# A change to a kernel

A Trainium2 kernel in raw Bass. Each change is traced through the code before it is run; then its result is given, and at the end why.

## The inputs

From the reference program:

~~~python
D_MODEL = 1024
BATCH = 1
SEQ = 1024
DEPTH = 2
N_MIXERS = 2
EPS = 1e-6
A_HEADS = 8
A_HEAD_DIM = D_MODEL // A_HEADS
A_KEY_DIM = A_HEADS * A_HEAD_DIM
A_VAL_DIM = A_HEADS * A_HEAD_DIM
A_QKV_DIM = 2 * A_KEY_DIM + A_VAL_DIM
A_IN_DIM = A_QKV_DIM + A_VAL_DIM + 2 * A_HEADS
CONV_WIDTH = 4
CHUNK = 64
B_HEADS = 8
B_HEAD_DIM = D_MODEL // B_HEADS
B_WIDTH = B_HEADS * B_HEAD_DIM
B_IN_DIM = 4 * B_WIDTH
Q_BLOCK = 128
N_A_LAYERS = (DEPTH + 1) // 2
N_B_LAYERS = DEPTH // 2
kernel_name = 'hybrid_gated_deltanet_stick_breaking'
_drawn_inputs = setup_inputs
def setup_inputs(seed: int = 0) -> dict:
    key = jax.random.key(seed)
    ks = jax.random.split(key, 14)
    f32 = jnp.float32
    x = jax.random.normal(ks[0], (BATCH, SEQ, D_MODEL), f32)
    norm_w = 1.0 + 0.02 * jax.random.normal(ks[1], (DEPTH, D_MODEL), f32)
    a_w_in = jax.random.normal(ks[2], (N_A_LAYERS, D_MODEL, A_IN_DIM), f32) * D_MODEL ** -0.5
    a_conv_w = jax.random.normal(ks[3], (N_A_LAYERS, CONV_WIDTH, A_QKV_DIM), f32) * CONV_WIDTH ** -0.5
    a_a_log = jnp.log(jax.random.uniform(ks[4], (N_A_LAYERS, A_HEADS), f32, 1.0, 16.0))
    dt = jnp.exp(jax.random.uniform(ks[5], (N_A_LAYERS, A_HEADS), f32, np.log(1e-3), np.log(1e-1)))
    a_dt_bias = dt + jnp.log(-jnp.expm1(-dt))
    a_o_norm = 1.0 + 0.02 * jax.random.normal(ks[6], (N_A_LAYERS, A_HEAD_DIM), f32)
    a_w_out = jax.random.normal(ks[7], (N_A_LAYERS, A_VAL_DIM, D_MODEL), f32) * A_VAL_DIM ** -0.5
    b_w_in = jax.random.normal(ks[8], (N_B_LAYERS, D_MODEL, B_IN_DIM), f32) * D_MODEL ** -0.5
    b_w_out = jax.random.normal(ks[9], (N_B_LAYERS, B_WIDTH, D_MODEL), f32) * B_WIDTH ** -0.5
    final_norm_w = 1.0 + 0.02 * jax.random.normal(ks[10], (D_MODEL,), f32)
    return {'x': x, 'norm_w': norm_w, 'a_w_in': a_w_in, 'a_conv_w': a_conv_w, 'a_a_log': a_a_log,
            'a_dt_bias': a_dt_bias, 'a_o_norm': a_o_norm, 'a_w_out': a_w_out,
            'b_w_in': b_w_in, 'b_w_out': b_w_out, 'final_norm_w': final_norm_w}
def setup_inputs(seed=0):
    import zlib
    import numpy as np
    out = dict(_drawn_inputs(seed))
    spreads = {}
    factors = {}
    for name, (base, spread) in spreads.items():
        noise = np.random.default_rng([zlib.crc32(name.encode()), seed]).standard_normal(out[name].shape)
        drawn = base * np.exp(spread * noise) if base else spread * noise
        out[name] = __import__('jax').numpy.asarray(drawn.astype(out[name].dtype))
    for name, factor in factors.items():
        out[name] = (out[name] * factor).astype(out[name].dtype)
    return out
~~~

## The kernel

This version passes the check below. Parts that the changes do not touch are left out, as marked.

~~~python
from contextlib import ExitStack
from math import log
import concourse.bass as bass
from concourse import mybir
ALU = mybir.AluOpType
ACT = mybir.ActivationFunctionType
F32 = mybir.dt.float32
F32R = mybir.dt.float32r
P = 128
D = 1024
T = 1024
KB = D // P
NC = T // P
H = 8
HALF = 512
MMS = 3 * KB
# ... lines 17 to 19 left out
FIRST_LEVEL = 4
# ... lines 21 to 27 left out
SLOT_FILL = (6, 9, 10, 8, 2, 8, 10, 11, 11, 11, 11, 11, 10, 8, 6, 6, 8, 6, 6, 8, 6, 6, 6, 8)
FILL_6 = (12,) * 8 + (0, 9, 9, 9, 10, 8, 6, 6, 8, 6, 6, 8, 6, 6, 6, 9)
FILL_7 = (7,) * 16 + (8,) * 8
EARLY = 6
HOME = 5
# ... lines 33 to 38 stand in the diff
    def wait(self, eng, rnd, n):
        eng.wait_ge(self.handle, (rnd + self.credit) * self.per + n)
def build(nc, x, norm_w, a_w_in, a_conv_w, a_a_log, a_dt_bias, a_o_norm, a_w_out,
          b_w_in, b_w_out, final_norm_w, out):
    V, A, G, PE = nc.vector, nc.scalar, nc.gpsimd, nc.tensor
    resid = nc.dram_tensor("resid", (2, KB - HOME, P, T), F32).ap()
    o_rows = nc.dram_tensor("o_rows", (EARLY, P, T), F32).ap()
# ... lines 46 to 50 left out
    wbo_v = b_w_out[0].rearrange("(k p) n -> p k n", p=P)
    with ExitStack() as ctx:
        def sb(name, shape, dt=F32, stack=ctx):
            return stack.enter_context(nc.sbuf_tensor(name, shape, dt))
        def sem(name):
            return ctx.enter_context(nc.semaphore(name))
        psum = ctx.enter_context(nc.psum_tensor("psum", [P, 8, HALF], F32))
        u_hi = sb("u_hi", [P, KB, T], F32R)
# ... lines 59 to 61 left out
        u_lo = sb("u_lo", [P, KB, T], F32R)
        home = sb("home", [P, HOME, T])
        w_raw = sb("w_raw", [P, 2, KB, P])
        w_hi = sb("w_hi", [P, 2, KB, P], F32R)
        w_lo = sb("w_lo", [P, 2, KB, P], F32R)
# ... lines 67 to 75 left out
        late = sb("late", [P, KB - HOME, T], stack=late_mem)
        def xT(cb):
            return home[:, cb, :] if cb < HOME else late[:, cb - HOME, :]
# ... lines 79 to 119 left out
        after = sb("after", [P, P], F32R, delta_mem)
# ... lines 121 to 153 left out
        o_all = sa("o_all", [P, H, T])
        attn_mem.close()
        def sig(name, per, credit=0):
            return Signal(sem(name), per, credit)
        phase = sem("phase")
        x_in = [sem(f"x_in{i}") for i in range(KB)]
        par_in, row_in, fin_in = sem("par_in"), sem("row_in"), sem("fin_in")
        w_in = [sem(f"w_in{i}") for i in range(2)]
        hi_done, lo_done = sem("hi_done"), sem("lo_done")
        proj_ready, proj_taken = sem("proj_ready"), sem("proj_taken")
# ... lines 164 to 169 stand in the diff
        cols_ready, cols_done = sem("cols_ready"), sem("cols_done")
        xt_ready = sem("xt_ready")
        xt_act, xt_dve = sem("xt_act"), sem("xt_dve")
        sq_done, acc_done = sig("sq_done", KB), sig("acc_done", KB - 1)
        nsum_ready, nln_done, nrs_done = sem("nsum_ready"), sem("nln_done"), sem("nrs_done")
        u_free = sem("u_free")
        rst_ready, rst_done = sem("rst_ready"), sem("rst_done")
        logit_done = sem("logit_done")
        masks_done, graw_hi = sem("masks_done"), sem("graw_hi")
        gate_pe, gate_dve, gate_act = sem("gate_pe"), sem("gate_dve"), sem("gate_act")
        fin_ready, fin_sum, fin_ln, fin_rs, fin_done = (sem(f"fin_{n}") for n in ("ready", "sum", "ln", "rs", "done"))
# ... lines 181 to 206 left out
        small_const = sem("small_const")
# ... lines 208 to 238 left out
        bo_done = sig("bo_done", 2, 1)
# ... lines 240 to 246 left out
        LAST = 4 * (OUT_B + 2)
        GATES = (-1, 3)
        B_COLS = (0, D, 3 * D, 2 * D)
        B_COLS = (0, D, 3 * D, 2 * D)
        SEQ = ["gate"] + [(part, h) for h in range(2) for part in "qkv"]
# ... lines 252 to 269 stand in the diff
                return t[:, slot].rearrange("p (k c) m -> p k (c m)", k=2)
            return t[:, slot, 0:heads_of(key)]
        def load_w(eng, key, src):
            n = NUMBER[key]
            if n >= 2:
                eng.wait_ge(lo_done, n - 1)
            eng.dma_start(tiles(w_raw, key), src).then_inc(w_in[n % 2], 16)
        def split_hi(key):
            n = NUMBER[key]
            A.wait_ge(w_in[n % 2], (n // 2 + 1) * 16)
            if n >= 2:
                A.wait_ge(proj_ready, FREED[SEQ[n - 2]])
            A.activation(tiles(w_hi, key), tiles(w_raw, key), ACT.Copy).then_inc(hi_done, 1)
        def split_lo(key):
            G.wait_ge(hi_done, NUMBER[key] + 1)
            G.tensor_tensor(tiles(w_lo, key), tiles(w_raw, key), tiles(w_hi, key).bitcast(F32),
# ... lines 286 to 293 stand in the diff
                if by_k:
                    k, half, part = m // 6, m % 6 // 3, m % 3
                else:
                    half, k, part = m // (3 * ks), m % (3 * ks) // 3, m % 3
                if m == 0:
                    PE.wait_ge(lo_done, n + 1)
                if k == 0 and part == 0 and n > 0:
# ... lines 301 to 306 stand in the diff
                               (u_hi, u_lo, u_hi)[part][:, k, half * HALF:(half + 1) * HALF],
                               start=k == 0 and part == 0, stop=k == ks - 1 and part == 2)
                if k == ks - 1 and part == 2:
                    mm.then_inc(proj_ready, 1)
                elif key == ("z", H - 1) and half == 1 and part == 2:
                    mm.then_inc(u_free, 1)
        def last_group(i):
            half, cb, key = i // KB, i % KB, ("last", i % KB // 4)
            PE.wait_ge(lo_done, NUMBER[key] + 1)
            PE.wait_ge(proj_taken, LAST_GROUP + i - 1)
            PE.wait_ge(ol_lo, 3 + half)
            c = slice(cb % 4 * P, (cb % 4 + 1) * P)
            for k in range(2):
                for part in range(3):
                    mm = PE.matmul(psum[:, i % 2], tiles((w_hi, w_hi, w_lo)[part], key)[:, k, c],
# ... lines 322 to 327 stand in the diff
        for t in range(H - 2):
            FILLS[t] = ([("z", t)] + [(part, t + 2) for part in "qkv"], 0, in_all(SLOT_FILL))
        ENDING = [("z", H - 2), ("z", H - 1)] + [("early", cb) for cb in range(KB)]
        FILLS[H - 2] = (ENDING, 0, in_all(FILL_6))
        FILLS[H - 1] = (ENDING, sum(FILL_6), [sum(FILL_6) + n for n in in_all(FILL_7)])
        assert FILLS[H - 1][2][-1] == sum(6 * heads_of(key) for key in ENDING)
# ... lines 334 to 336 left out
        def fill(t, s):
            blocks, first, last = fill_range(t, s)
            for key in blocks:
                size = 6 * heads_of(key)
                lo, hi = max(first, 0), min(last, size)
                if lo < hi:
                    products(key, lo, hi)
                first, last = first - size, last - size
        def ended(t, s):
            blocks, first, last = fill_range(t, s)
            ends = []
            for key in blocks:
                size = 6 * heads_of(key)
                for half, end in enumerate((size - 3 if key in BY_K else size // 2, size)):
                    if first < end <= last:
                        ends.append((key, half))
                first, last = first - size, last - size
# ... lines 354 to 356 left out
        def half_range(half):
            return slice(half * HALF, (half + 1) * HALF)
        STEP_AT = [sum(sum(STEP_FILL, ())[:n]) for n in range(4 * NC + 1)]
# ... lines 360 to 382 left out
        def _(sp):
# ... lines 384 to 389 left out
            for cb in range(KB):
                c = slice(cb * P, (cb + 1) * P)
                sp.dma_start(x_stage[:, :, c], x_v[:, :, c]).then_inc(x_in[cb], 16)
                if cb == 0:
                    load_w(sp, "gate", wa_v[:, :, 4 * D - 112:4 * D + 16])
# ... lines 395 to 397 left out
            load_w(sp, ("q", 0), of_a(("q", 0)))
            sp.wait_ge(xt_act, KB)
            sp.wait_ge(xt_dve, KB)
            for k in range(HOME, KB):
                sp.dma_start(resid[0, k - HOME], xT(k)).then_inc(res_out, 16)
            load_w(sp, ("k", 0), of_a(("k", 0)))
            sp.wait_ge(res_out, 16 * (KB - HOME))
# ... lines 405 to 408 left out
            for key in (("v", 0), ("q", 1), ("k", 1)):
                load_w(sp, key, of_a(key))
            def store_o(t, half):
                og_done.wait(sp, t, half + 1)
                sp.dma_start(o_rows[t, :, half_range(half)], o_nrm[:, :]).then_inc(o_out[half], 16)
            def load_next(key):
                load_w(sp, key, wao_v[:, 0:EARLY, key[1] * P:(key[1] + 1) * P] if key[0] == "early" else of_a(key))
            for t in range(-1, H - 2):
                n = NUMBER["v", t + 2]
                load_next(SEQ[n])
                if t >= 1:
                    store_o(t - 1, 1)
                load_next(SEQ[n + 1])
                load_next(SEQ[n + 2])
                if t >= 0:
                    store_o(t, 0)
                load_next(SEQ[n + 3])
            load_next(("early", 1))
            store_o(H - 3, 1)
            load_next(("early", 2))
            for half in range(2):
                sp.wait_ge(o_out[half], 16 * EARLY)
            for k in range(EARLY):
                sp.wait_ge(u_free, k + 1)
                sp.dma_start(o_raw[:, k, :], o_rows[k]).then_inc(o_back[k], 16)
            for cb in range(3, HOME + 1):
                load_next(("early", cb))
            tok_ready.wait(sp, H - 1, 4)
            norm_done.wait(sp, H - 1, 2)
            for k in range(HOME, KB):
                sp.dma_start(xT(k), resid[0, k - HOME]).then_inc(late_in, 16)
            for cb in range(HOME + 1, KB):
                load_next(("early", cb))
            for i in range(2):
                load_w(sp, ("last", i), wao_v[:, EARLY:H, i * HALF:(i + 1) * HALF])
            def of_b(h, b):
                return wb_v[:, :, h * P + B_COLS[b]:(h + 1) * P + B_COLS[b]]
            for b in range(2):
                load_w(sp, ("b", 0, b), of_b(0, b))
            for k in range(HOME, KB):
                sp.wait_ge(proj_taken, LAST_GROUP + KB + k + 1)
                sp.dma_start(resid[1, k - HOME], xT(k)).then_inc(res_out, 16)
            sp.wait_ge(res_out, 32 * (KB - HOME))
            arrive(sp)
            for b in range(2, 4):
                load_w(sp, ("b", 0, b), of_b(0, b))
# ... lines 455 to 470 stand in the diff
            for i in range(4):
                sp.wait_ge(out_done[i], 16 * (NC // 4))
        @block.gpsimd
        def _(pool):
            def select(view, base, channel, pattern, op, fill, n):
                pool.wait_ge(consts, n)
                G.affine_select(out=view, in_=view, compare_op=op, fill=fill, base=base,
                                pattern=pattern, channel_multiplier=channel).then_inc(consts, 1)
            G.memset(ident[:, :], 0.0).then_inc(consts, 1)
            select(ident[:, :], 0, 1, [[-1, P]], ALU.not_equal, 1.0, 1)
            def add_squares(rnd, cb):
                sq_done.wait(pool, rnd, cb + 1)
                if cb >= 2:
                    acc_done.wait(pool, rnd, cb - 1)
                G.tensor_tensor(acc[:, :], acc[:, :], sq[:, cb % 2], ALU.add).then_inc(acc_done.handle, 1)
            n = 2
            for t in (upto[:, :], after_f, level[:, :, :]):
                G.memset(t, 1.0).then_inc(consts, 1)
# ... lines 489 to 492 left out
            def blocks_of(view, size, odd, n):
                pairs = view.shape[1]
                select(view, -size if odd else 0, 1, [[-(2 if odd else 1) * size, pairs]] + [[0, m] for m in view.shape[2:]],
                       ALU.is_ge, 0.0, n)
                select(view, (2 * size if odd else size) - 1, -1,
                       [[(2 if odd else 1) * size, pairs]] + [[0, m] for m in view.shape[2:]], ALU.is_ge, 0.0, n + 1)
            def levels(first, last, n):
                for l in range(first, last):
                    size = 1 << (l + FIRST_LEVEL - 1)
                    view = level[:, l, :].rearrange("p (a b c) -> p a b c", b=2, c=size)
                    blocks_of(view, size, True, n)
                    select(view, 0, 0, [[0, P // (2 * size)], [-1, 2], [0, size]], ALU.is_ge, 0.0, n + 2)
# ... lines 505 to 511 left out
            split_lo("gate")
            for cb in range(1, KB):
                add_squares(0, cb)
                if cb == KB - 2:
                    split_lo(("q", 0))
            arrive(pool)
            all_arrived(pool, 1)
            G.memset(raw[:, :, 0:3], 0.0).then_inc(consts, 1)
            n = levels(1, LEVELS, n + 1)
            G.memset(own_block[:, :], 1.0).then_inc(consts, 1)
            blocks_of(own_block[:, :], SMALL, False, n + 1)
            n += 3
            assert n == CONSTS_A
            pool.wait_ge(consts, CONSTS_A)
            pool.wait_ge(consts_d, 2)
            G.tensor_copy(after[:, :], after_f).then_inc(masks_done, 1)
            G.tensor_copy(ones_r[:, :], ones[:, :]).then_inc(masks_done, 1)
            def decay_sums(h, n):
# ... lines 530 to 532 left out
                G.tensor_tensor(sumT[:, n], upto[:, :].unsqueeze(1).broadcast_to((P, NC, P)),
                                g_parts[:, n].bitcast(F32)[:, h, :].unsqueeze(2).broadcast_to((P, NC, P)),
                                ALU.mult).then_inc(sum_in.handle, 1)
            def level_mask(h, l, g):
# ... lines 537 to 542 left out
                G.tensor_tensor(Lb[:, g], half_of(dec, g), level[:, l:l + 1, :].broadcast_to((P, 4, P)), ALU.mult
                                ).then_inc(lb_done[g].handle, 1)
            def early_lo(k):
                pool.wait_ge(oe_hi, k + 1)
                G.tensor_tensor(u_lo[:, k, :], o_raw[:, k, :], u_hi[:, k, :].bitcast(F32),
                                ALU.subtract).then_inc(oe_lo, 1)
            def prepare(h, s):
                if s == 3:
                    args_ready.wait(pool, h, 3)
                    dT = decT[:, h % 2]
                    G.tensor_tensor(dT, dT, upto[:, :].unsqueeze(1).broadcast_to((P, NC, P)), ALU.mult
                                    ).then_inc(dec_mask.handle, 1)
                for l, at in enumerate((5, 6, LEVEL_AT[1] + 1, LEVEL_AT[2] + 1)):
# ... lines 556 to 560 left out
            split_lo(("k", 0))
            split_lo(("v", 0))
# ... lines 563 to 565 left out
            split_lo(("q", 1))
            split_lo(("k", 1))
            for t in range(-1, H):
                for s in range(SLOTS):
                    if t + 1 < H:
                        prepare(t + 1, s)
                    if t == H - 2 and 8 <= s < 8 + EARLY // 2:
                        for k in (2 * s - 16, 2 * s - 15):
                            early_lo(k)
                    for key in blocks_ended(t, s):
                        split_lo(after_next(key))
            for cb in range(1, KB):
                if cb == KB // 2:
                    split_lo(("b", 0, 0))
                add_squares(1, cb)
            split_lo(("b", 0, 1))
# ... lines 582 to 584 left out
            G.memset(causal[:, :], BIG).then_inc(consts, 1)
            select(causal[:, :], -1, 1, [[-1, P]], ALU.is_ge, -BIG, n + 1)
            def serve_b(h):
                for b in range(4):
                    split_lo(after_next(("b", h, b)))
                    if b == 2:
                        scale_gate(h)
            def scale_gate(h):
                pool.wait_ge(proj_taken, FIRST["b", h, 2] + 2)
                G.tensor_tensor(b_raw[:, 2], b_raw[:, 2], rsb[:, :], ALU.mult).then_inc(gn_done.handle, 1)
            pool.wait_ge(nrs_done, 2)
# ... lines 596 to 605 stand in the diff
                if cb >= 3:
                    acc_done.wait(act, rnd, cb - 2)
                A.activation(acc[:, :] if cb == 0 else sq[:, cb % 2], xT(cb), ACT.Square
                             ).then_inc(sq_done.handle, 1)
            def u_upper(rnd, cb):
                col = NORM_COL + KB * rnd + cb
                A.activation(u_hi[:, cb, :], xT(cb), ACT.Copy, scale=cols[:, col:col + 1]
                             ).then_inc(u_hi_done, 1)
            def inverse_rms(rnd):
                act.wait_ge(nsum_ready, rnd + 1)
                A.activation(rsb[:, :], banks(2), ACT.Ln, bias=eps_d[:, 0:1], scale=1.0 / D).then_inc(nln_done, 1)
                act.wait_ge(nln_done, rnd + 1)
# ... lines 618 to 625 stand in the diff
            A.preload_act_table_set(LN_EXP)
            def transposed(cb):
                if cb % 2 == 0:
                    for half in range(2):
                        act.wait_ge(xt_ready, 2 * cb + half + 1)
                        A.activation(xT(cb)[:, half_range(half)], psum[:, (2 * cb + half) % 6 + 2],
                                     ACT.Copy).then_inc(xt_act, 1)
# ... lines 633 to 636 left out
            for cb in range(KB):
# ... lines 638 to 640 left out
                if cb == 0:
                    split_hi("gate")
                if cb == KB - 2:
                    split_hi(("q", 0))
            act.wait_ge(consts_d, 4)
            act.wait_ge(xt_ready, 2 * KB)
            for half in range(2):
                take("gate", half, gate_T[:, half_range(half)])
            inverse_rms(0)
            arrive(act)
            split_hi(("k", 0))
# ... lines 652 to 663 left out
            A.activation(g_parts[:, 0], graw[:, :, :], ACT.Copy).then_inc(graw_hi, 1)
# ... lines 665 to 670 left out
            def square_kq(h):
                for n, s in enumerate((1, 0)):
# ... lines 673 to 685 left out
            def silu_vz(t):
# ... lines 687 to 689 left out
                if t >= 0:
                    act.wait_ge(proj_taken, FIRST["z", t] + 2)
# ... lines 692 to 712 left out
            def early_hi(k):
                act.wait_ge(o_back[k], 16)
                A.activation(u_hi[:, k, :], o_raw[:, k, :], ACT.Copy).then_inc(oe_hi, 1)
            def recur(t, s):
                n = s // 3
                if s % 3 == 1:
                    vn_ready.wait(act, t, n + 1)
                    A.activation(v_new[:, :], psum[:, 2, P:2 * P], ACT.Copy).then_inc(vn_done.handle, 1)
# ... lines 721 to 726 left out
            def prepare(h, s):
# ... lines 728 to 742 left out
                if s == 3:
                    norm_done.wait(act, h, 1)
                    args_ready.wait(act, h, 3)
                    A.activation(flat(dec), banks(4), ACT.Copy).then_inc(dec_ready.handle, 1)
                if s == LEVEL_AT[1] - 1:
                    qg_done.wait(act, h, 1)
                for l in range(1, LEVELS):
                    if s == LEVEL_AT[l] - 1:
                        for g in range(2):
                            inv_mm[g].wait(act, h, 3 * l - 2)
                            A.activation(inv[:, g], bank(4 + 2 * g), ACT.Copy).then_inc(inv_ev[g].handle, 1)
                    if s == LEVEL_AT[l]:
                        for g in range(2):
                            inv_mm[g].wait(act, h, 3 * l - 1)
                            A.activation(Xs[:, g], bank(4 + 2 * g), ACT.Copy).then_inc(inv_ev[g].handle, 1)
# ... lines 758 to 761 left out
            split_hi(("k", 1))
            for t in range(-1, H):
                for s in range(SLOTS):
# ... lines 765 to 776 left out
                    if t == H - 2 and 8 <= s < 8 + EARLY // 2:
# ... lines 778 to 781 left out
                    for key in blocks_ended(t, s):
                        split_hi(after_next(key))
            norm_scale(H - 1, 1)
            late_hi(H - 1, 1)
            for cb in range(KB):
                if cb == KB // 2:
                    split_hi(("b", 0, 0))
                act.wait_ge(proj_taken, LAST_GROUP + KB + cb + 1)
                if cb == EARLY:
                    act.wait_ge(proj_ready, FREED["last", 1])
                u_upper(1, cb)
                square(1, cb)
            split_hi(("b", 0, 1))
# ... lines 795 to 797 left out
            def take_b(nh, e):
# ... lines 799 to 806 left out
                take(("b", nh, b), half, b_raw[:, b, half_range(half)])
                if half == 1:
                    split_hi(after_next(("b", nh, b)))
# ... lines 810 to 819 left out
            def attend(h, follow):
                fill = Fill(None if not follow else lambda e: take_b(h + 1, e), MMS)
                for s in range(NC):
# ... lines 823 to 830 left out
                    elif follow:
                        softplus(h + 1, s + 2 - NC)
                    if s == 1:
                        gn_done.wait(act, h, 1)
# ... lines 835 to 842 stand in the diff
                softplus(0, s)
# ... lines 844 to 855 stand in the diff
                    act.wait_ge(fin_sum, n)
                A.activation(sq[:, 0], banks(FIN_BANKS[n % 4]), ACT.Square,
                             accum_out=fin_s[:, n, 0:1]).then_inc(fin_sum, 1)
                act.wait_ge(fin_sum, n + 1)
# ... lines 860 to 864 left out
        def _(dve):
            def u_lower(rnd, cb):
                col = NORM_COL + KB * rnd + cb
                dve.wait_ge(u_hi_done, KB * rnd + cb + 1)
# ... lines 869 to 878 stand in the diff
            V.memset(rows[:, :], 0.0).then_inc(consts_d, 1)
            V.memset(ones[:, :], 1.0).then_inc(consts_d, 1)
            V.memset(q_scale[:, :], -0.5 * log(P)).then_inc(consts_d, 1)
            V.memset(eps_d[:, :], EPS).then_inc(consts_d, 1)
            dve.wait_ge(cols_ready, 1)
            V.tensor_copy(cols[:, :], psum[:, 0, 0:P]).then_inc(cols_done, 1)
            def transposed(cb):
                if cb % 2 == 1:
                    for half in range(2):
                        dve.wait_ge(xt_ready, 2 * cb + half + 1)
                        V.tensor_copy(xT(cb)[:, half_range(half)],
# ... lines 890 to 908 left out
            V.tensor_scalar(gtmp[:, 0], gtmp[:, 0], 1.0, None, ALU.add).then_inc(gate_dve, 1)
# ... lines 910 to 913 left out
            V.tensor_tensor(gtmp[:, 1], logits[:, :, H:2 * H],
                            row_a[:, 1:2, :].broadcast_to((P, NC, H)), ALU.add).then_inc(gate_dve, 1)
            dve.wait_ge(gate_act, 5)
            V.scalar_tensor_tensor(out=gtmp[:, 3], in0=gtmp[:, 1], scalar=0.0, in1=gtmp[:, 2],
                                   op0=ALU.max, op1=ALU.add).then_inc(gate_dve, 1)
# ... lines 919 to 924 left out
            V.tensor_tensor(g_parts[:, 1], graw[:, :, :], g_parts[:, 0].bitcast(F32), ALU.subtract
# ... lines 926 to 931 left out
            def conv_tap(h, tap_no):
# ... lines 933 to 935 left out
                if w == 0:
# ... lines 937 to 942 left out
                    dve.wait_ge(proj_taken, FIRST["qkv"[s], h] + 2)
                    V.tensor_scalar(conv[:, s], tap, by, None, ALU.mult).then_inc(convs.handle, 1)
                else:
                    convs.wait(dve, h, tap_no)
                    V.scalar_tensor_tensor(out=conv[:, s], in0=tap, scalar=by, in1=conv[:, s],
                                           op0=ALU.mult, op1=ALU.add).then_inc(convs.handle, 1)
            def take_a(key, half):
                part, h = key
                slot = 0 if part in "qv" or key == ("z", H - 1) else 1
# ... lines 952 to 964 left out
                dve.wait_ge(proj_ready, FIRST[key] + half + 1)
                V.tensor_tensor(raw[:, slot, 3 + half * HALF:3 + (half + 1) * HALF], psum[:, half],
                                rsb[:, half_range(half)], ALU.mult).then_inc(proj_taken, 1)
            def add_output(cb, group, first_late):
                half = (group - FIRST["early", 0]) % 2 if group < LAST_GROUP else (group - LAST_GROUP) // KB
                if cb >= HOME:
                    dve.wait_ge(late_in, first_late)
                dve.wait_ge(proj_ready, group + 1)
                V.tensor_tensor(xT(cb)[:, half_range(half)], psum[:, group % 2], xT(cb)[:, half_range(half)], ALU.add
                                ).then_inc(proj_taken, 1)
# ... lines 975 to 979 left out
            def late_lo(t, half, n):
                dve.wait_ge(ol_hi, n)
                V.tensor_tensor(u_lo[:, t, half_range(half)], o_raw[:, t, half_range(half)],
                                u_hi[:, t, half_range(half)].bitcast(F32), ALU.subtract
                                ).then_inc(ol_lo, 1)
# ... lines 985 to 992 left out
            def norm_o(t, half):
# ... lines 994 to 999 left out
                if t >= EARLY:
                    dve.wait_ge(proj_ready, FIRST["z", H - 1] + 2)
                    dst = o_raw[:, t, half_range(half)]
                V.tensor_tensor(dst, o_nrm[:, :], z_s[:, half_range(half)], ALU.mult).then_inc(og_done.handle, 1)
            def recur(t, s):
# ... lines 1005 to 1011 left out
                if s % 3 == 2 and n < NC - 1:
# ... lines 1013 to 1015 left out
                    else:
                        state_done.wait(dve, t, n)
                        V.scalar_tensor_tensor(out=state[:, (n + 1) % 2], in0=state[:, n % 2],
                                               scalar=gates[:, t, 3, n:n + 1], in1=psum[:, 2, 2 * P:3 * P],
                                               op0=ALU.mult, op1=ALU.add).then_inc(state_done.handle, 1)
# ... lines 1021 to 1045 left out
            def small_blocks(h):
# ... lines 1047 to 1049 left out
                V.tensor_reduce(small_L[:, :, :], flat4(Lb).rearrange("p (n b c) -> p n c b", n=NC, b=BLOCKS),
                                axis=mybir.AxisListType.X, op=ALU.add).then_inc(small_in.handle, 1)
                V.tensor_copy(small_T[:, :, :], own).then_inc(small_in.handle, 1)
                small_in.wait(dve, h, 1)
                V.tensor_tensor(small_L[:, :, :], own, small_L[:, :, :], ALU.subtract).then_inc(small_in.handle, 1)
# ... lines 1055 to 1103 left out
            V.tensor_reduce(own_col[:, :], ident[:, :].rearrange("p (b c) -> p c b", b=BLOCKS),
                            axis=mybir.AxisListType.X, op=ALU.add).then_inc(small_const, 1)
# ... lines 1106 to 1140 left out
            for i in range(2, 2 * KB):
                add_output(i % KB, LAST_GROUP + i, 16 * (KB - HOME))
# ... lines 1143 to 1147 left out
            def scale_qk(h):
                dve.wait_ge(proj_taken, FIRST["b", h, 1] + 2)
# ... lines 1150 to 1162 left out
            def softplus_sum(h, s):
                w, slot, bk = (Q_BLOCKS[s] + 1) * P, s % 2, 2 + 2 * (s % 2)
                soft_c.wait(dve, h, s + 1)
                V.scalar_tensor_tensor(out=soft[:, slot, 0:w], in0=banks(bk)[:, 0:w], scalar=0.0,
                                       in1=soft[:, slot, 0:w], op0=ALU.max, op1=ALU.add
                                       ).then_inc(sp_done.handle, 1)
            def scan(h, s):
                w, slot = (Q_BLOCKS[s] + 1) * P, s % 2
                sp_done.wait(dve, h, s + 1)
                V.tensor_tensor_scan(stick[:, slot, 0:w][:, ::-1], soft[:, slot, 0:w][:, ::-1],
                                     soft[:, slot, 0:w][:, ::-1], 0.0, ALU.add, ALU.bypass
                                     ).then_inc(scan_done.handle, 1)
            def exponent(h, s):
                w, slot, bk = (Q_BLOCKS[s] + 1) * P, s % 2, 2 + 2 * (s % 2)
                scan_done.wait(dve, h, s + 1)
                V.tensor_tensor(stick[:, slot, 0:w], banks(bk)[:, 0:w], stick[:, slot, 0:w],
                                ALU.subtract).then_inc(arg_done.handle, 1)
# ... lines 1180 to 1185 left out
            def gate_out(h, part_no):
                half = 1 - part_no
                t = slice(half * HALF, (half + 1) * HALF)
                dst = o_all[:, h, t] if isinstance(h, int) else \
                    o_all[:, bass.ds(h, 1), t].rearrange("p a t -> p (a t)")
                av_ready.wait(dve, h, (4, 8)[part_no])
                bg_done.wait(dve, h, 1)
                V.tensor_tensor(dst, psum[:, 7], b_g[:, t], ALU.mult).then_inc(bo_done.handle, 1)
            def attend(h, follow):
                for s in range(NC):
                    ahead = (h, s + 1) if s + 1 < NC else (h + 1, 0)
                    there = follow or s + 1 < NC
# ... lines 1198 to 1201 left out
                    elif follow:
# ... lines 1203 to 1209 left out
                        exponent(*ahead)
                    copy_aT(h, s, 1)
                    if s == 0:
                        scale_v(h, 1)
                    if s == 4:
# ... lines 1215 to 1222 stand in the diff
            dve.wait_ge(consts, CONSTS_A + 2)
            scale_qk(0)
            mask(0, 0)
            softplus_sum(0, 0)
            mask(0, 1)
            scan(0, 0)
            exponent(0, 0)
# ... lines 1230 to 1247 stand in the diff
                if n >= 4:
                    dve.wait_ge(out_done[n % 4], 16 * (n // 4))
                V.scalar_tensor_tensor(out=fin_o[:, n % 4], in0=banks(FIN_BANKS[n % 4]), scalar=fin_s[:, n, 1:2],
                                       in1=fin_w[:, :], op0=ALU.mult, op1=ALU.mult).then_inc(fin_done, 1)
        @block.tensor
        def _(pe):
            def block_sum(rnd):
                acc_done.wait(pe, rnd, KB - 1)
                pe.wait_ge(consts_d, 2)
                for half in range(2):
                    mm = PE.matmul(psum[:, 2 + half], ones[:, :], acc[:, half * HALF:(half + 1) * HALF],
                                   start=True, stop=True)
                mm.then_inc(nsum_ready, 1)
            def rms_to_tokens(rnd):
                pe.wait_ge(nrs_done, rnd + 1)
                for n in range(NC):
                    mm = PE.matmul(psum[:, 5, n:n + 1], rsb[:, n * P:(n + 1) * P], ident[:, 0:1],
# ... lines 1265 to 1268 left out
            PE.transpose(psum[:, 0, 0:P], rows[:, :], ident[:, :]).then_inc(cols_ready, 1)
            pe.wait_ge(cols_done, 1)
            for cb in range(KB):
                pe.wait_ge(x_in[cb], 16)
                for half in range(2):
# ... lines 1274 to 1277 left out
                    for i in range(4):
                        mm = PE.transpose(psum[:, n % 6 + 2, i * P:(i + 1) * P],
                                          x_stage[:, 4 * half + i, cb * P:(cb + 1) * P], ident[:, :])
                    mm.then_inc(xt_ready, 1)
                if cb >= 3:
                    products("gate", 6 * (cb - 3), 6 * (cb - 2))
            products("gate", 6 * (KB - 3), 6 * KB)
# ... lines 1285 to 1288 left out
            products(("q", 0), 0, MMS)
            rms_to_tokens(0)
            pe.wait_ge(proj_taken, 2)
            for n in range(NC):
                mm = PE.transpose(gate_bank[:, n, :], gate_T[:, n * P:(n + 1) * P], ident[:, :])
            mm.then_inc(gate_pe, 1)
            products(("q", 0), MMS, 2 * MMS)
# ... lines 1296 to 1301 left out
            for i, m in enumerate((upto, after, ones)):
                dst = psum[:, 4, 64 * i:64 * i + 64]
                if m is after:
                    for n in range(2):
                        mm = PE.matmul(dst, m[:, :], g_parts[:, n].rearrange("p h n -> p (h n)"), start=n == 0, stop=n == 1)
                else:
                    mm = PE.matmul(dst, m[:, :], flat_g, start=True, stop=True)
                mm.then_inc(gate_pe, 1)
            for part in "kv":
                products((part, 0), 0, 2 * MMS)
            def sum_squares_o(t, half):
                osq_done.wait(pe, t, half + 1)
                PE.matmul(psum[:, 5 if half == 0 else 2], ones[:, :], o_sq[:, :], start=True, stop=True
                          ).then_inc(osum_ready.handle, 1)
            def recur(t, s):
                n, c = s // 3, t % 2
                half, quarter = n // 4, slice(n % 4 * P, (n % 4 + 1) * P)
                if s % 3 == 0 and n > 0:
                    state_done.wait(pe, t, n)
                    PE.matmul(psum[:, 2, 0:P], kT[:, c, n, :], state[:, n % 2], start=True, stop=True
# ... lines 1322 to 1443 left out
            products(("b", 0, 0), 0, 36)
            block_sum(1)
            arrive(pe)
            products(("b", 0, 0), 36, 2 * MMS)
            products(("b", 0, 1), 0, 2 * MMS)
            rms_to_tokens(1)
            for b in range(2, 4):
                products(("b", 0, b), 0, 2 * MMS)
            def project(h, first, last):
                for b in range(4):
                    lo, hi = max(first - 2 * MMS * b, 0), min(last - 2 * MMS * b, 2 * MMS)
                    if lo < hi:
                        products(("b", h, b), lo, hi)
            def scores(h, s):
                w, bk, qb = (Q_BLOCKS[s] + 1) * P, 2 + 2 * (s % 2), Q_BLOCKS[s]
                for c in range(0, w, HALF):
                    n = min(HALF, w - c)
                    mm = PE.matmul(psum[:, bk + c // HALF, 0:n], b_q[:, qb * P:(qb + 1) * P],
                                   b_k[:, c:c + n], start=True, stop=True)
                mm.then_inc(sc_ready.handle, 1)
            def transpose_a(h, s, g):
# ... lines 1465 to 1471 left out
                for blk in range(4 * g, 4 * g + n):
                    mm = PE.transpose(psum[:, 6, blk % 4 * P:(blk % 4 + 1) * P],
                                      stick[:, s % 2, blk * P:(blk + 1) * P], ident[:, :])
                mm.then_inc(at_ready.handle, 1)
            def weigh(h, s):
                qb = Q_BLOCKS[s]
                t = slice(qb % 4 * P, (qb % 4 + 1) * P)
                at_done.wait(pe, h, sum(gs <= s for gs, _ in GROUPS))
                if s == 0:
                    vt_done.wait(pe, h, 2)
                elif s == 4:
                    bo_done.wait(pe, h, 1)
                for blk in range(qb + 1):
                    mm = PE.matmul(psum[:, 7, t], b_v[:, blk, :], aT[:, s % 2, blk],
                                   start=blk == 0, stop=blk == qb)
                mm.then_inc(av_ready.handle, 1)
            def transpose_v(h, half):
                if half == 0:
                    pe.wait_ge(proj_taken, FIRST["b", h, 3] + 2)
                    bo_done.wait(pe, h - 1, 2)
                else:
                    vt_done.wait(pe, h, 1)
                for i in range(4):
                    n = 4 * half + i
                    mm = PE.transpose(psum[:, 7, i * P:(i + 1) * P],
                                      b_raw[:, 3, n * P:(n + 1) * P], ident[:, :])
                mm.then_inc(vt_ready.handle, 1)
            def attend(h, follow):
# ... lines 1500 to 1505 stand in the diff
                    elif follow:
                        if s + 2 == NC:
                            bqk_done.wait(pe, h + 1, 2)
# ... lines 1509 to 1529 stand in the diff
                scores(0, s)
            for h in range(H - 1):
                attend(h, True)
# ... lines 1533 to 1540 stand in the diff
            for n in range(NC):
                if n >= 4:
                    pe.wait_ge(fin_done, n - 3)
                for cb in range(KB):
                    mm = PE.transpose(psum[:, FIN_BANKS[n % 4] + cb // 4, cb % 4 * P:(cb % 4 + 1) * P],
                                      xT(cb)[:, n * P:(n + 1) * P], ident[:, :])
# ... lines 1547 to 1563 left out
~~~

## The check

Each version is built for the chip and then run in the instruction-level simulator with its race detector on. The run must end, and the outputs must be finite and agree with the reference within bounds. A version can fail by a data race, a semaphore race, a deadlock, NaN or inf, wrong values, a read of memory that it has not written, or a refusal by the build. The simulator fills memory that was never written with NaN and refuses most reads of bytes that still belong to an earlier tile.

## Change 1, to the kernel above

~~~diff
--- before.py
+++ after.py
@@ -33,6 +33,10 @@
 LATE_AT = {(6, 18): (6, 0), (7, 5): (6, 1), (7, 17): (7, 0)}
 STEP_FILL = ((4, 8, 6, 23), (4, 8, 5, 11), (4, 6, 4, 10), (4, 5, 3, 9), (4, 5, 0, 8), (4, 4, 0, 6),
              (2, 1, 0, 0), (4, 4, 14, 22))
+PRE = 3
+LAST_FILL = ((0, 2, 2, 8), (4, 4, 4, 6), (4, 4, 4, 6), (4, 4, 3, 6), (4, 4, 0, 8), (5, 3, 0, 8), (6, 2, 0, 6),
+             (5, 4, 3, 3))
+SPLIT_AT = {0: (0, 1, 2), 1: (3, 4), 2: (5, 6)}
 class Signal:
     def __init__(self, handle, per, credit=0):
         self.handle, self.per, self.credit = handle, per, credit
@@ -164,6 +168,7 @@
         u_hi_done, u_lo_done = sem("u_hi_done"), sem("u_lo_done")
         res_out, late_in = sem("res_out"), sem("late_in")
         o_out, o_back = [sem(f"o_out{i}") for i in range(2)], [sem(f"o_back{i}") for i in range(EARLY)]
+        ob_hi, ob_lo = sem("ob_hi"), sem("ob_lo")
         oe_hi, oe_lo, ol_hi, ol_lo = sem("oe_hi"), sem("oe_lo"), sem("ol_hi"), sem("ol_lo")
         out_done = [sem(f"out_done{i}") for i in range(4)]
         consts, consts_d, consts_a = sem("consts"), sem("consts_d"), sem("consts_a")
@@ -252,18 +257,19 @@
         for t in range(H):
             SEQ += [("z", t)] + ([(part, t + 2) for part in "qkv"] if t + 2 < H else [])
         SEQ += [("early", cb) for cb in range(KB)] + [("last", i) for i in range(2)]
-        SEQ += [("b", h, b) for h in range(H) for b in range(4)] + [("out", cb) for cb in range(KB)]
+        SEQ += [("b", h, b) for h in range(H) for b in range(4)] + [("pre", cb) for cb in range(PRE)]
+        SEQ += [("out", cb) for cb in range(PRE, KB - 1)] + [("fin", 0), ("out", KB - 1)]
         NUMBER = {key: n for n, key in enumerate(SEQ)}
         FIRST, FREED = {}, {}
         n_groups = 0
         for key in SEQ:
             FIRST[key] = n_groups
-            n_groups += 8 if key[0] == "last" else 2
+            n_groups += 8 if key[0] == "last" else 2 * PRE if key[0] == "fin" else 2
             FREED[key] = n_groups
         FREED["last", 0] -= 4
         LAST_GROUP = FIRST["last", 0]
         def heads_of(key):
-            return EARLY if key[0] == "early" else 2 if key[0] == "last" else KB
+            return {"early": EARLY, "last": 2, "pre": H - 1, "fin": PRE}.get(key[0], KB)
         def tiles(t, key):
             slot = NUMBER[key] % 2
             if key[0] == "last":
@@ -286,8 +292,8 @@
                             ALU.subtract).then_inc(lo_done, 1)
         def after_next(key):
             return SEQ[NUMBER[key] + 2]
-        U_ROUND = {"gate": 0, ("b", 0, 0): 1, ("out", 0): 2}
-        BY_K = ("gate", ("z", H - 1), ("early", 0), ("b", 0, 0), ("out", 0))
+        U_ROUND = {"gate": 0, ("b", 0, 0): 1}
+        BY_K = ("gate", ("z", H - 1), ("early", 0), ("b", 0, 0), ("pre", 0))
         def products(key, first, last):
             n, by_k, ks = NUMBER[key], key in BY_K, heads_of(key)
             for m in range(first, last):
@@ -301,6 +307,10 @@
                     PE.wait_ge(proj_taken, FIRST[key] + half - 1)
                 if key in U_ROUND and half == 0 and part == 0:
                     PE.wait_ge(u_lo_done, KB * U_ROUND[key] + k + 1)
+                if key == ("pre", 0) and half == 0 and part == 0:
+                    PE.wait_ge(ob_lo, k + 1)
+                if key[0] == "out" and k == H - 1 and part == 0:
+                    PE.wait_ge(ol_lo, 5)
                 if key == ("early", 0) and half == 0 and part == 0:
                     PE.wait_ge(oe_lo, k + 1)
                 mm = PE.matmul(psum[:, half], (w_hi, w_hi, w_lo)[part][:, n % 2, k],
@@ -322,6 +332,27 @@
                                    (u_hi, u_lo, u_hi)[part][:, EARLY + k, half * HALF:(half + 1) * HALF],
                                    start=k == 0 and part == 0, stop=k == 1 and part == 2)
             mm.then_inc(proj_ready, 1)
+        def fin_group(i):
+            cb, half, key = i // 2, i % 2, ("fin", 0)
+            PE.wait_ge(lo_done, NUMBER[key] + 1)
+            PE.wait_ge(proj_taken, FIRST[key] + i - 1)
+            for part in range(3):
+                mm = PE.matmul(psum[:, half], tiles((w_hi, w_hi, w_lo)[part], key)[:, cb],
+                               (u_hi, u_lo, u_hi)[part][:, H - 1, half_range(half)], start=part == 0, stop=part == 2)
+            mm.then_inc(proj_ready, 1)
+        PRE_AT = [sum(sum(LAST_FILL, ())[:n]) for n in range(4 * NC + 1)]
+        assert PRE_AT[-1] == PRE * 6 * (H - 1)
+        def pre_products(first, last):
+            for cb in range(PRE):
+                size = 6 * (H - 1)
+                lo, hi = max(first - cb * size, 0), min(last - cb * size, size)
+                if lo < hi:
+                    products(("pre", cb), lo, hi)
+        def pre_ended(s):
+            size = 6 * (H - 1)
+            return [(cb, half) for cb in range(PRE)
+                    for half, end in enumerate((size - 3 if cb == 0 else size // 2, size))
+                    if PRE_AT[4 * s] < cb * size + end <= PRE_AT[4 * s + 4]]
         def in_all(fill):
             return [sum(fill[:s + 1]) for s in range(len(fill))]
         FILLS = {-1: ([(part, 1) for part in "qkv"], 0, [n * 3 // 4 for n in in_all(SLOT_FILL)])}
@@ -455,16 +486,18 @@
             for h in range(1, H):
                 for b in range(4):
                     load_w(sp, ("b", h, b), of_b(h, b))
-            for b in range(2):
-                load_w(sp, ("out", b), wbo_v[:, :, b * P:(b + 1) * P])
+            for cb in range(PRE):
+                load_w(sp, ("pre", cb), wbo_v[:, 0:H - 1, cb * P:(cb + 1) * P])
             arrive(sp)
             all_arrived(sp, 3)
             for k in range(HOME, KB):
                 sp.dma_start(xT(k), resid[1, k - HOME]).then_inc(late_in, 16)
             sp.dma_start(fin_w[:, :], final_norm_w.rearrange("(a n) -> a n", a=1).broadcast_to((P, D))
                          ).then_inc(fin_in, 16)
-            for n in range(2, KB):
-                load_w(sp, ("out", n), wbo_v[:, :, n * P:(n + 1) * P])
+            for cb in range(PRE, KB):
+                if cb == KB - 1:
+                    load_w(sp, ("fin", 0), wbo_v[:, H - 1, 0:PRE * P].rearrange("p (c m) -> p c m", m=P))
+                load_w(sp, ("out", cb), wbo_v[:, :, cb * P:(cb + 1) * P])
             for n in range(NC):
                 sp.wait_ge(fin_done, n + 1)
                 sp.dma_start(out_v[n], fin_o[:, n % 4]).then_inc(out_done[n % 4], 16)
@@ -596,10 +629,16 @@
             serve_b(0)
             for h in range(1, H):
                 serve_b(h)
+            for k in range(H - 1):
+                pool.wait_ge(ob_hi, k + 1)
+                G.tensor_tensor(u_lo[:, k, :], o_all[:, k, :], u_hi[:, k, :].bitcast(F32), ALU.subtract
+                                ).then_inc(ob_lo, 1)
+            split_lo(("pre", 2))
+            split_lo(after_next(("pre", 1)))
             arrive(pool)
             all_arrived(pool, 3)
-            for cb in range(KB - 2):
-                split_lo(("out", cb + 2))
+            for key in SEQ[NUMBER["pre", 2] + 2:]:
+                split_lo(key)
         @block.scalar
         def _(act):
             def square(rnd, cb):
@@ -618,8 +657,9 @@
                 A.activation(rsb[:, :], rsb[:, :], ACT.Exp, scale=-0.5).then_inc(nrs_done, 1)
             def output_upper(k):
                 if k == 0:
-                    act.wait_ge(proj_ready, FIRST["out", 0])
-                A.activation(u_hi[:, k, :], o_all[:, k, :], ACT.Copy).then_inc(u_hi_done, 1)
+                    act.wait_ge(proj_ready, FIRST["pre", 0])
+                bo_done.wait(act, k, 2)
+                A.activation(u_hi[:, k, :], o_all[:, k, :], ACT.Copy).then_inc(ob_hi, 1)
             def take(key, half, dst):
                 act.wait_ge(proj_ready, FIRST[key] + half + 1)
                 A.activation(dst, psum[:, half], ACT.Copy).then_inc(proj_taken, 1)
@@ -835,8 +875,13 @@
                         bo_done.wait(act, h - 1, 2)
                         A.activation(b_g[:, :], b_raw[:, 2], ACT.Silu).then_inc(bg_done.handle, 1)
                         A.preload_act_table_set(LN_EXP)
-                    if not follow and s < H - 1:
-                        output_upper(s)
+                    if not follow:
+                        for k in SPLIT_AT.get(s, ()):
+                            output_upper(k)
+                        if s == 4:
+                            split_hi(("pre", 2))
+                        if s == 7:
+                            split_hi(after_next(("pre", 1)))
                     fill.to(STEP_AT[4 * s + 2])
                 fill.to(QUAD - MMS)
             for s in range(2):
@@ -844,12 +889,11 @@
             for h in range(H - 1):
                 attend(h, True)
             attend(H - 1, False)
+            output_upper(H - 1)
             arrive(act)
             all_arrived(act, 3)
-            output_upper(H - 1)
-            for cb in range(KB - 2):
-                act.wait_ge(proj_taken, FIRST["out", cb] + 2)
-                split_hi(("out", cb + 2))
+            for key in SEQ[NUMBER["pre", 2] + 2:]:
+                split_hi(key)
             for n in range(NC):
                 act.wait_ge(fin_ready, n + 1)
                 if n >= 2:
@@ -869,10 +913,13 @@
                 V.scalar_tensor_tensor(out=u_lo[:, cb, :], in0=xT(cb), scalar=cols[:, col:col + 1],
                                        in1=u_hi[:, cb, :].bitcast(F32), op0=ALU.mult, op1=ALU.subtract
                                        ).then_inc(u_lo_done, 1)
-            def output_lower(rnd, k):
-                dve.wait_ge(u_hi_done, KB * rnd + k + 1)
-                V.tensor_tensor(u_lo[:, k, :], o_all[:, k, :], u_hi[:, k, :].bitcast(F32),
-                                ALU.subtract).then_inc(u_lo_done, 1)
+            def add_block(key, cb, half):
+                n = FIRST[key] + half + (2 * cb if key[0] == "fin" else 0)
+                if cb >= HOME:
+                    dve.wait_ge(late_in, 32 * (KB - HOME))
+                dve.wait_ge(proj_ready, n + 1)
+                V.tensor_tensor(xT(cb)[:, half_range(half)], psum[:, half], xT(cb)[:, half_range(half)], ALU.add
+                                ).then_inc(proj_taken, 1)
             def rms_by_tokens(rnd):
                 dve.wait_ge(rst_ready, rnd + 1)
                 V.tensor_copy(rs_tok[:, :], psum[:, 5, 0:NC]).then_inc(rst_done, 1)
@@ -1215,8 +1262,9 @@
                         gate_out(h, 0)
                     if s == 5 and follow:
                         scale_qk(h + 1)
-                    if not follow and s < H - 1:
-                        output_lower(2, s)
+                    if not follow:
+                        for cb, half in pre_ended(s):
+                            add_block(("pre", cb), cb, half)
                 gate_out(h, 1)
             dve.sem_inc(bo_done.handle, 2)
             dve.wait_ge(rst_done, 2)
@@ -1230,18 +1278,14 @@
             for h in range(H - 1):
                 attend(h, True)
             attend(H - 1, False)
+            dve.wait_ge(ob_hi, H)
+            V.tensor_tensor(u_lo[:, H - 1, :], o_all[:, H - 1, :], u_hi[:, H - 1, :].bitcast(F32), ALU.subtract
+                            ).then_inc(ol_lo, 1)
             arrive(dve)
             all_arrived(dve, 3)
-            def add_block(cb, half):
-                if cb >= HOME:
-                    dve.wait_ge(late_in, 32 * (KB - HOME))
-                dve.wait_ge(proj_ready, FIRST["out", cb] + half + 1)
-                V.tensor_tensor(xT(cb)[:, half_range(half)], psum[:, half], xT(cb)[:, half_range(half)], ALU.add
-                                ).then_inc(proj_taken, 1)
-            output_lower(2, H - 1)
-            for cb in range(KB):
-                for half in range(2):
-                    add_block(cb, half)
+            for key in SEQ[NUMBER["pre", PRE - 1] + 1:]:
+                for i in range(2 * PRE if key[0] == "fin" else 2):
+                    add_block(key, i // 2 if key[0] == "fin" else key[1], i % 2)
             dve.wait_ge(fin_in, 16)
             for n in range(NC):
                 dve.wait_ge(fin_rs, n + 1)
@@ -1500,6 +1544,7 @@
                 fill = Fill(None if not follow else lambda m: project(h + 1, m, m + 1), 1)
                 for s in range(NC):
                     after_scores, after_first, after_sums, step_end = STEP_AT[4 * s + 1:4 * s + 5]
+                    pre = PRE_AT[4 * s:4 * s + 5]
                     if s + 2 < NC:
                         arg_done.wait(pe, h, s + 1)
                         scores(h, s + 2)
@@ -1509,21 +1554,27 @@
                         arg_done.wait(pe, h, s + 1)
                         scores(h + 1, s + 2 - NC)
                     fill.to(after_scores)
+                    if not follow:
+                        pre_products(pre[0], pre[1])
                     if s == 0:
                         transpose_v(h, 0)
                     transpose_a(h, s, 0)
                     fill.to(after_first)
+                    if not follow:
+                        pre_products(pre[1], pre[2])
                     if s >= 1:
                         weigh(h, s - 1)
-                    if not follow and s >= 1:
-                        products(("out", 0), 6 * s - 6, 6 * s)
                     fill.to(after_sums)
+                    if not follow:
+                        pre_products(pre[2], pre[3])
                     if s == 0:
                         transpose_v(h, 1)
                     transpose_a(h, s, 1)
                     if s == NC - 1:
                         weigh(h, s)
                     fill.to(step_end)
+                    if not follow:
+                        pre_products(pre[3], pre[4])
             all_arrived(pe, 2)
             bqk_done.wait(pe, 0, 2)
             for s in range(2):
@@ -1533,8 +1584,10 @@
             attend(H - 1, False)
             bo_done.wait(pe, H - 1, 2)
             arrive(pe)
-            products(("out", 0), 6 * KB - 6, 6 * KB)
-            for cb in range(1, KB):
+            for cb in range(PRE, KB):
+                if cb == KB - 1:
+                    for i in range(2 * PRE):
+                        fin_group(i)
                 products(("out", cb), 0, 2 * MMS)
             all_arrived(pe, 3)
             pe.wait_ge(proj_taken, n_groups)
~~~

### Trace

1. The diff, hunk by hunk.
- Constants `PRE`, `LAST_FILL`, `SPLIT_AT` are added.
- Semaphores `ob_hi` and `ob_lo` are added.
- `SEQ` ends in pre 0-2, out 3-6, fin 0, out 7; group counts and `heads_of` follow (pre 7 heads, fin 3 tiles).
- `U_ROUND` and `BY_K`: ("out", 0) goes, ("pre", 0) joins `BY_K`.
- `products`: waits on `ob_lo` for pre 0 and on `ol_lo` >= 5 for out keys.
- `fin_group`, `PRE_AT`, `pre_products`, `pre_ended` are added, on PSUM banks 0 and 1.
- SP: loads pre 0-2, arrives, passes barrier 3, then loads late tiles, out 3-6, fin, out 7.
- Pool: writes `u_lo` for seven heads, then `split_lo` of pre 2 and of `after_next(("pre", 1))`, then arrives.
- ACT: `output_upper` signals `ob_hi`; `attend(7)` gains splits at s 4 and s 7; `output_upper(H - 1)` moves before the barrier.
- DVE: `add_block` in `attend(7)`; head 7's `u_lo` before the barrier; a key loop after it.
- PE: pre products in each step; the out/fin order after arriving.

2. Fill sums. The rows of `LAST_FILL` give 12, 18, 18, 17, 16, 16, 14, 15, cumulative 12, 30, 48, 65, 81, 97, 111, 126. `PRE * 6 * (H - 1)` is 3*6*7 = 126, so the new assert holds.

3. Pre 0 inputs. At k = 0 PE waits `ob_lo` >= 1, in s 0. ACT runs `output_upper(0)`, (1), (2) at s 0 after `bo_done.wait(act, k, 2)`. For k = 6 the target is (6+1)*2+2 = 16, and DVE supplies 2 + 7*2 = 16 by the end of `attend(6)`. Overwriting `u_hi` waits on `proj_ready` >= `FIRST["pre", 0]`, so the last head's projections have finished reading it. Pool's `u_lo` write follows `ob_hi`, so it inherits that order. These bytes are ordered. Does ACT need, before its s 0 uppers, something PE issues only after the pre products? Part of ACT's step is left out, so this cannot be closed. The visible work (scores two steps ahead, `transpose_v(h, 0)`, `transpose_a(h, s, 0)`) is issued by PE before `pre[1]`.

4. PSUM banks in `attend(7)`. Pre 0 ends at 39 and 42, both in s 2. Pre 1 ends at 63 (s 3) and 84 (s 5). Pre 2 ends at 105 (s 6) and 126 (s 7). Pre 1 half 0 starts at m = 42, in the last portion of s 2 (34, 38, 42, 48), and waits `proj_taken` >= `FIRST["pre", 1]` - 1. DVE's `add_block(("pre", 0), 0, 0)` at the end of its s 2 supplies that. Its preceding `copy_aT(h, 2, 1)` concerns a transpose PE has already issued. Pre 1 half 1 at m = 63 needs pre 0 half 1 taken, also s 2. Pre 2 half 0 at m = 84 needs pre 1 half 0 taken, at DVE's s 3. Banks 0 and 1 turn over in order.

5. Weights of pre 0, 1 and 2. `serve_b(7)` and `take_b` for head 7 split `after_next(("b", 7, 2))` = pre 0 and `after_next(("b", 7, 3))` = pre 1. SP's load of pre 2 waits for pre 0's low split, which is satisfied. ACT's `split_hi(("pre", 2))` at s 4 waits for pre 0's products, finished in PE's s 2. Pool's `split_lo(("pre", 2))` follows seven `ob_hi` waits, all met by s 2. PE first needs pre 2 in s 5. This closes.

6. The next block. At s 7 ACT issues `split_hi(after_next(("pre", 1)))`. `after_next` is `SEQ[NUMBER[key] + 2]`; the order is pre 1, pre 2, out 3, so the key is ("out", 3). Its first line is `A.wait_ge(w_in[n % 2], (n // 2 + 1) * 16)`. Number n - 2 is pre 1 and has the same parity. Each load adds 16, so after pre 1 the semaphore holds (n // 2) * 16. Only the load of out 3 raises it to the target.

7. Where is out 3 loaded? SP's order is contiguous in the diff: `load_w(sp, ("pre", cb), ...)` for cb 0, 1, 2; `arrive(sp)`; `all_arrived(sp, 3)`; late tiles; `fin_w`; then `for cb in range(PRE, KB):` with `load_w(sp, ("out", cb), ...)`, whose first trip is out 3. No earlier load of it exists. The load therefore lies behind barrier 3.

8. Does barrier 3 need ACT? The bodies of `arrive` and `all_arrived` are left out; the calls show `arrive` on SP, Pool, ACT, DVE and PE before the third wait, with one `phase` semaphore. ACT's `arrive(act)` comes after `attend(H - 1, False)` and so after the stuck wait. Could the barrier open without ACT? The others are checked too:
- Pool runs `split_lo(after_next(("pre", 1)))` before `arrive(pool)`. That waits `hi_done` >= number of out 3 plus 1, which only ACT's blocked activation gives.
- DVE runs `dve.wait_ge(ob_hi, H)` before `arrive(dve)`. The eighth `ob_hi` comes from `output_upper(H - 1)`, after `attend(H - 1, False)` on ACT, so behind the same wait.
- PE can finish and arrive.

Three of five engines cannot make their third arrival. A barrier covering any of them stays shut.

9. The cycle is: SP at `all_arrived(sp, 3)` needs ACT, Pool and DVE; ACT needs `w_in` from SP's out 3 load; Pool needs ACT's `hi_done`; DVE needs ACT's `ob_hi`. ACT is in program order, so later instructions cannot release it. In the old order nothing past barrier 3 was split before it: only out 0 and out 1 were, and both were loaded before `arrive(sp)`.

10. Remaining places, briefly. The source of `fin` is `wbo_v[:, H - 1, 0:384]` viewed as [P, 3, P], matching `tiles` of 3 heads. `fin_group` i waits `proj_taken` >= FIRST + i - 1, so its bank's previous group has been drained. `ol_lo` >= 5 is four late halves of layer A plus one for head 7. The new Pool and DVE subtractions use SBUF only. No fault met before the stall appears in these.

11. Weighing. Steps 6 to 9 give a circular wait that does not depend on timing and is met in the last step of the last head. The only soft point is the unseen barrier body, and all three blocked arrivals support the reading. No race or bad value is visible before it. The forecast is a hang.

Verdict before the run: it deadlocks (chance of passing: 3 in 100).

### Result

The version deadlocked.

~~~text
DeadlockException: Deadlock detected!
simulate(): machine quiescent with 7 timeline(s) still parked — deadlock:
  Core 0: PL waits for ACT, ACT waits for SP, SP waits for PL.
  Core 0: PL is stuck at I-789 (TensorTensor, kernel.py:291): hi_done (Sem114) is 78 and must be >= 79. ACT I-2583 (Activation, kernel.py:288) would add 1, but comes 1 instruction after I-2582, where ACT is stuck; 5 more instructions would add to it.
  Core 0: ACT is stuck at I-2582 (EventSemaphore, just before kernel.py:288): w_in0 (Sem112) is 624 and must be >= 640. SP I-286 (DMACopy, kernel.py:282) would add 16, but comes 4 instructions after I-281, where SP is stuck; 2 more instructions would add to it.
  Core 0: SP is stuck at I-281 (DMACopy, kernel.py:494): phase (Sem100) is 12 and must be >= 15. PL I-790 (Drain, just before kernel.py:291) would add 1, but comes 1 instruction after I-789, where PL is stuck; 2 more instructions would add to it.
  Core 0: PE is stuck at I-12862 (EventSemaphore, just before kernel.py:316): lo_done (Sem115) is 78 and must be >= 79. PL I-789 (TensorTensor, kernel.py:291) would add 1, but PL is stuck at it; 5 more instructions would add to it.
  Core 0: DVE is stuck at I-5785 (TensorTensor, kernel.py:1282): ob_hi (Sem130) is 7 and must be >= 8. ACT I-2585 (Activation, kernel.py:662) would add 1, but comes 2 instructions after I-2582, where ACT is stuck.
~~~

## Trying a fix

Trace steps 6 to 9 found this fault: `w_in0` at 624 of 640 is the missing load of `("out", 3)`, number 78; `phase` at 12 of 15 holds that load, while `hi_done` 78 and `ob_hi` 7 keep Pool and DVE from arriving.

~~~diff
--- before.py
+++ after.py
@@ -489,4 +489,5 @@
             for cb in range(PRE):
                 load_w(sp, ("pre", cb), wbo_v[:, 0:H - 1, cb * P:(cb + 1) * P])
+            load_w(sp, ("out", PRE), wbo_v[:, :, PRE * P:(PRE + 1) * P])
             arrive(sp)
             all_arrived(sp, 3)
@@ -495,5 +496,5 @@
             sp.dma_start(fin_w[:, :], final_norm_w.rearrange("(a n) -> a n", a=1).broadcast_to((P, D))
                          ).then_inc(fin_in, 16)
-            for cb in range(PRE, KB):
+            for cb in range(PRE + 1, KB):
                 if cb == KB - 1:
                     load_w(sp, ("fin", 0), wbo_v[:, H - 1, 0:PRE * P].rearrange("p (c m) -> p c m", m=P))
~~~

The load of out 3 now precedes `arrive(sp)`. Its own wait, `lo_done` >= 77, was already met at the stall, where the count was 78, so ACT, Pool and DVE can reach the barrier. The load count and order are unchanged, and the later loop starts at out 4. The new load touches only `w_raw`, whose slot the low split of pre 1 has released. The remaining risk is a fault in the fin and out tail that never ran. Chance of passing: 88 in 100.

The patched version passed the check.

The run confirms that the early load opens the third barrier and that the out and fin tail, which the hang had hidden, passes the check; the patched version was not run on a chip. The patch cures the fault: it adds no wait and keeps every part of the change, including the early split of out 3. Out 3 was the one block split before the barrier and loaded behind it, so the printed lines show no other block with this fault.

## Why change 1 failed

A load whose data an engine must consume before its arrival at a barrier may not be issued behind that barrier by the loading engine. The rule follows from the code's program order and is borne out by the message. Before the change the loads of out 0 and out 1, the blocks split early, stood ahead of `arrive(sp)`. A chip would likely hang too: the Trainium skill's page on debugging hangs names unsatisfiable semaphore waits as a cause.

The trace in hindsight. Steps 6 to 9 decided the case and hold. Step 8 rested on the left-out bodies of `arrive` and `all_arrived`; the message settles that doubt, since `phase` stood three short of its target. Step 3 left open whether ACT's uppers at s 0 could block PE. The run reached ACT's s 7, and the patched version keeps those lines and passes, so no deadlock lies there. The trace named no second fault, and the passing run showed none.

To carry over. When a change moves the split of a weight block, or any other use of loaded data, ahead of an all-engine barrier, find the load of exactly that data, resolving `after_next` through the new `SEQ`, and check that the loading engine issues it before its own wait at that barrier.
